# A change to a kernel

A Trainium2 kernel in Tile. Each change is traced through the code before it is run; then its result is given, and at the end why.

## The inputs

From the reference program:

~~~python
D_MODEL = 1024
BATCH = 1
SEQ = 512
DEPTH = 1
N_META = 16
BLOCK = 128
PAD = BLOCK - N_META
WINDOW = 128
A_HEADS = 8
A_KV_HEADS = 2
A_HEAD_DIM = 64
B_HEADS = 8
B_HEAD_DIM = 64
B_Q_RANK = 256
B_KV_RANK = 128
IDX_HEADS = 4
IDX_DIM = 64
TOPK_MAX = 256
N_BUCKETS = 32
MAX_DISTANCE = 128
TOTAL_HEADS = A_HEADS + B_HEADS
D_FF = -(-8 * D_MODEL // (3 * 256)) * 256
EPS = 1e-6
NEG = -1e30
IN_WIDTHS = (A_HEADS * A_HEAD_DIM, A_KV_HEADS * A_HEAD_DIM, A_KV_HEADS * A_HEAD_DIM,
             B_Q_RANK, B_KV_RANK, IDX_HEADS * IDX_DIM, IDX_DIM, IDX_HEADS, 2 * D_MODEL)
IN_SPLITS = tuple(sum(IN_WIDTHS[:i + 1]) for i in range(len(IN_WIDTHS) - 1))
D_IN = sum(IN_WIDTHS)
HEAD_DIM = 64
A_HEADS_2 = D_MODEL // 256
A_V_DIM = 2 * HEAD_DIM
A_WIDTH = A_HEADS_2 * A_V_DIM
B_HEADS_2 = D_MODEL // 128
B_KV_HEADS = max(1, B_HEADS_2 // 4)
B_GROUP = B_HEADS_2 // B_KV_HEADS
B_WIDTH = B_HEADS_2 * HEAD_DIM
D_FF_2 = -(-8 * D_MODEL // (3 * 256)) * 256
VA_W = A_WIDTH
def setup_inputs(seed=0):
    out = dict(first_inputs(seed))
    for name, value in second_inputs(seed + 1).items():
        if name != "x":
            out[name + "_2"] = value
    return out
def setup_inputs(seed=0):
    import zlib
    import numpy as np
    out = dict(_drawn_inputs(seed))
    spreads = {}
    factors = {'b_gates': 8.0,
     'q_norm_g': 8.0,
     'kv_norm_g': 4.826,
     'idx_k_ln_g': 3.27,
     'idx_k_ln_b': 5.704,
     'sinks': 8.0,
     'norm_mix_2': 3.536,
     'lambda_q1_2': 8.0,
     'lambda_k1_2': 3.091,
     'subln_gain_2': 6.679,
     'sink_logits_2': 64.0,
     'norm_ffn_2': 4.061,
     'norm_final_2': 8.052,
     'lambda_q2_2': 8.0,
     'lambda_k2_2': 8.0}
    for name, (base, spread) in spreads.items():
        noise = np.random.default_rng([zlib.crc32(name.encode()), seed]).standard_normal(out[name].shape)
        drawn = base * np.exp(spread * noise) if base else spread * noise
        out[name] = jnp.asarray(drawn.astype(out[name].dtype))
    for name, factor in factors.items():
        out[name] = (out[name] * factor).astype(out[name].dtype)
    return out
~~~

## The kernel

This version passes the check below. Parts that the changes do not touch are left out, as marked.

~~~python
import math
from contextlib import ExitStack
import concourse.bass as bass
import concourse.tile as tile
from concourse import mybir
from concourse.masks import make_identity
from concourse._compat import with_exitstack
F32 = mybir.dt.float32
F16 = mybir.dt.float16
BF16 = mybir.dt.bfloat16
AF = mybir.ActivationFunctionType
ALU = mybir.AluOpType
AX = mybir.AxisListType
PSUM = bass.MemoryType.PSUM
DRAM = bass.MemoryType.DRAM
P = 128
T = 512
NM = 16
NR = 4
MC = NM * NR
NT = T + MC
D = 1024
KD = D // P
# ... lines 24 to 27 left out
FILL = -3e38
TAKEN = -3.4e38
UNTAKEN = -3.35e38
# ... lines 31 to 40 stand in the diff
        self.load_ahead, self.split_after = load_ahead, split_after
        self.staged, self.ready, self.nl, self.ns, self.at = {}, {}, 0, 0, 0
    def add(self, parts, kt, cols, lo="v", pieces=1, dst=None):
        self.specs.append((parts, kt, cols, lo, pieces, dst))
    def load(self, piece=None):
        n = self.nl
        parts, kt, cols, _, pieces, _ = self.specs[n]
# ... lines 48 to 58 left out
    def split(self):
        n = self.ns
        while self.nl <= n:
            self.load()
        _, kt, cols, lo_engine, pieces, dst = self.specs[n]
        m = kt * cols
        st = self.staged.pop(n)
        if dst is None:
            hi = self.pool.tile([P, 2048], F16, tag="whi", name=f"whi{n}")
            lo = self.pool.tile([P, 2048], BF16, tag="wlo", name=f"wlo{n}")
        else:
            hi, lo = dst()
        eng = self.nc.vector if lo_engine == "v" else self.nc.gpsimd
        self.ready[n] = tuple(x[:, :m].rearrange("p (k c) -> p k c", k=kt) for x in (hi, lo))
        self.ns += 1
        def piece(e):
            c = slice(e * m // pieces, (e + 1) * m // pieces)
            self.nc.scalar.copy(hi[:, c], st[:, c])
            eng.tensor_sub(lo[:, c], st[:, c], hi[:, c])
        if pieces > 1:
            return piece
        piece(0)
# ... lines 81 to 93 left out
        self.todo = []
# ... lines 95 to 105 left out
def together(main, beside=()):
# ... lines 107 to 114 left out
    for _ in g:
        pass
@with_exitstack
def two_blocks(ctx: ExitStack, tc: tile.TileContext, a: dict, out: bass.AP, dbg=None):
    nc = tc.nc
    pe, act, dve, pool = nc.tensor, nc.scalar, nc.vector, nc.gpsimd
    const = ctx.enter_context(tc.tile_pool(name="const", bufs=1))
    wpool = ctx.enter_context(tc.tile_pool(name="w", bufs=3))
    big = ctx.enter_context(tc.tile_pool(name="big", bufs=1))
    tmp = ctx.enter_context(tc.tile_pool(name="tmp", bufs=3))
    sm = ctx.enter_context(tc.tile_pool(name="sm", bufs=4))
    psum = ctx.enter_context(tc.tile_pool(name="psum", bufs=2, space=PSUM))
    dram = ctx.enter_context(tc.tile_pool(name="dram", bufs=1, space=DRAM))
    PS_BUFS = {"mm": 2, "sc": 3, "tp": 2, "pv": 1}
    def bank(tag, name):
        return psum.tile([P, 512], F32, tag=tag, name=name, bufs=PS_BUFS[tag])
    turn = [0]
    def wide(name):
        turn[0] += 1
        return bank(("mm", "sc", "mm", "sc", "sc", "tp", "tp")[turn[0] % 7], name)
    def dump(name, t):
        if dbg is not None and name in dbg:
            nc.sync.dma_start(dbg[name], t)
    w_in, w_in2 = a["w_in"], a["w_in_2"]
    later = Later()
    W = Weights(nc, wpool, later, load_ahead=3, split_after=SPLIT_AFTER)
    def cols(src, c0, n, kt=KD, lo="v", **more):
# ... lines 142 to 147 left out
    cols(w_in, 768, 256, lo="p")
# ... lines 149 to 191 left out
                t = [big.tile([P, 4096], F16, tag="oTh", name="keep1h"), big.tile([P, 4096], BF16, tag="oTl", name="keep1l")]
# ... lines 193 to 201 left out
    gcol = const.tile([P, sum(n for _, n in COLS) + 16], F32, name="gcol")
    NCOL = sum(n for _, n in COLS)
# ... lines 204 to 206 left out
    mT = ep.tile([P, 2, KD, MC], F32, name="mT")
# ... lines 208 to 212 left out
    col, r0 = {}, 0
    for name, n in COLS:
        col[name] = r0
        r0 += n
    ident = const.tile([P, P], F32, name="ident")
# ... lines 218 to 220 left out
    mhalf = const.tile([P, 8], F32, name="mhalf")
    dve.memset(mhalf, -0.5)
    act.activation(sm.tile([P, 8], F32, tag="rs", name="first"), mhalf, AF.Square)
    def gc(name, k=0):
# ... lines 225 to 233 stand in the diff
    relb = const.tile([33, 16], F32, name="relb")
    def small_inputs():
        nc.sync.dma_start(bc, a["l_rows"].partition_broadcast(P))
        nc.sync.dma_start(hmask, a["c_hmask"])
        nc.sync.dma_start(relb[0:32, :], a["rel_bias"])
        nc.sync.dma_start(oh, a["c_onehot"])
        pool.memset(relb[32:33, :], 1.0)
# ... lines 241 to 249 stand in the diff
            dve.tensor_tensor_reduce(out=lj, in0=lv[:, 2 * j, :], in1=lv[:, 2 * j + 1, :], scale=1.0, scalar=0.0,
                                     op0=ALU.mult, op1=ALU.add, accum_out=ls[:, j : j + 1])
# ... lines 252 to 255 left out
    rv = dram.tile([8, 2, 384], F32, name="rv")
    def bias_rows():
        for j in range(2):
            pr = bank("sc", f"prv{j}")
# ... lines 260 to 264 left out
        t = sm.tile([P, 8], F32, tag="rs", name="rs")
# ... lines 266 to 269 left out
        pr = bank("sc", "spread")
# ... lines 271 to 275 left out
    def ssq_cols(parts, n, pr=None, c0=0):
        pr = bank("sc", "ssq") if pr is None else pr
# ... lines 278 to 282 left out
    def mm3(ps, l, r, start, stop):
        pe.matmul(ps, l[0], r[0], start=start, stop=False)
        pe.matmul(ps, l[0], r[1], start=False, stop=False)
        pe.matmul(ps, l[1], r[0], start=False, stop=stop)
    def gemm(ps, w, c0, x, kt=KD, m=P, k0=0, first=True, last=True):
# ... lines 288 to 292 left out
    def gemm_nat(ps, w, c0, n, x, kt=KD):
# ... lines 294 to 297 left out
    def split(hi, lo, src, scale=None, hi_eng="a", lo_eng="v"):
        if scale is None:
            (act.copy if hi_eng == "a" else dve.tensor_copy)(hi, src)
            (dve if lo_eng == "v" else pool).tensor_sub(lo, src, hi)
        else:
            act.activation(hi, src, AF.Copy, scale=scale)
            dve.scalar_tensor_tensor(lo, src, scale, hi, op0=ALU.mult, op1=ALU.subtract)
    def t512(name, w=T):
        return tmp.tile([P, w], F32, tag="t", name=name, bufs=5)
    def split_q(dst, h0, ps, R, c, c1=None):
# ... lines 308 to 313 left out
        hi = tmp.tile([P, T], F16, tag="qh", name="qh", bufs=2)
        lo = tmp.tile([P, T], F16, tag="ql", name="ql", bufs=2)
# ... lines 316 to 321 left out
    KW = NM + T
    def split_k(kd, kl, h0, j, ps, psm, R, dup_lo=False):
# ... lines 324 to 335 left out
    def feat(hi, lo, c0=0, n=T):
# ... lines 337 to 339 left out
    W.at = 1
# ... lines 341 to 345 left out
    for k in range(KD):
# ... lines 347 to 356 left out
        for m in range(2):
            mm3(piq[m], tuple(z[:, k, m * P : m * P + P] for z in wiq), (xh[:, k, 0:T], xl[:, k, 0:T]), k == 0, k == KD - 1)
    sms = const.tile([P, 2, MC], F32, name="sms")
    mg = t512("mg").rearrange("p (k c) -> p k c", c=MC)
# ... lines 361 to 368 stand in the diff
        dve.reduce_sum(sms[:, j, :], sqm[j].rearrange("p (c k) -> p c k", k=KD), axis=AX.X)
    def x_norm():
        pr = ssq_cols([acc], 4)
# ... lines 372 to 376 left out
    def x_spread():
        spread(R1[:, 0:T], rn1, range(4))
        spread(R1[:, T:NT], rn1, [4])
    later(2000, x_norm)
    later(4500, x_spread)
# ... lines 382 to 389 stand in the diff
    iqs = ap.tile([P, 4, T], F16, tag="qs", name="iqs")
# ... lines 391 to 397 stand in the diff
    lnst = ap.tile([P, 4, 5], F32, name="lnst")
    dve.memset(ikn, 0.0)
    dve.memset(lnst, 0.0)
    wn = W.next()
# ... lines 402 to 411 stand in the diff
        m = MC if t == 4 else P
        pnat.append(bank(tag, f"nat{t}"))
        run(gemm_nat(pnat[t][:m, 0:196], wn, 0, 196, feat(xh, xl, t * P, m)))
    def nat_out(t):
        m = MC if t == 4 else P
        ps = pnat[t]
        r = rn1[:m, t : t + 1]
        act.activation(ikn[:m, t, 0, :], ps[:m, 128:192], AF.Copy, scale=r, accum_out=lnst[:m, 0, t : t + 1])
        if t < 4:
            dve.tensor_scalar(iwn[:, t, :], ps[:, 192:196], r, 1.0 / 16, op0=ALU.mult, op1=ALU.mult)
            split(vAh[:, t, :], vAl[:, t, :], ps[:, 0:128], r)
        else:
            vm = t512("vmA")[:MC, 0:P]
            dve.tensor_scalar_mul(vm, ps[:m, 0:128], r)
            expand(vAxh, vAxl, vm.rearrange("p (n d) -> p n d", n=2).unsqueeze(2).to_broadcast([MC, 2, 4, 64]),
                   2, 4, "vAx")
    for t, tag in enumerate(("sc", "tp", "tp", "pv")):
        nat(t, tag)
    later.flush()
    for t in range(4):
        nat_out(t)
# ... lines 433 to 442 left out
    rstd_of(lnst[:, 3, :], lnst[:, 2, :], 5, 64)
# ... lines 444 to 451 stand in the diff
        for t in range(4):
            pe.transpose(pik[:, t * P : (t + 1) * P], ikn[:, t].rearrange("p a d -> p (a d)"), ident)
        act.activation(ikv[:, NM:], pik, AF.Identity, scale=gc("ln_g"), bias=gc("ln_b"))
        pim = bank("tp", "pim")
        pe.transpose(pim[:, 0:NM], ikn[0:NM, 4].rearrange("p a d -> p (a d)"), ident[:NM, :NM])
        act.activation(ikv[:, 0:NM], pim[:, 0:NM], AF.Identity, scale=gc("ln_g"), bias=gc("ln_b"))
        act.copy(ikh, ikv)
        dve.tensor_sub(ikl, ikv, ikh)
# ... lines 460 to 467 left out
    def index_scores():
        for i in range(4):
            wd = NM + P * (i + 1)
            sc = ap.tile([P, wd], F32, name=f"sel{i}")
# ... lines 472 to 489 left out
    def select():
        for i in range(4):
# ... lines 492 to 495 left out
            if i == 0:
                neg = t512("selneg")[:, :wd]
                act.mul(neg, sc[:, ::-1], -1.0)
                sc = neg
# ... lines 500 to 512 left out
    kdA = ap.tile([P, 2, KW], F16, name="kdA")
# ... lines 514 to 531 stand in the diff
        ps = bank("mm", "ak")
        yield from gemm(ps, w, 0, xf)
        psm = bank("sc", "akm")
# ... lines 535 to 538 left out
        ps = bank("mm", "bkv")
# ... lines 540 to 546 left out
        def norm():
            pr = ssq_cols([cS], 5)
# ... lines 549 to 562 left out
    def both(*gens):
        for g in gens:
            yield from g
# ... lines 566 to 569 left out
    class Unit:
# ... lines 571 to 619 stand in the diff
        act.copy(hi, pv)
        dve.tensor_sub(lo, pv, hi)
    def pause(cost):
        yield cost
    def slots(units, fill, fill_total, beside=(), gap=None):
        cost = [0.0 if u is None else u.cost for u in units]
        total = sum(cost) * 1.0
        n = len(units)
# ... lines 628 to 664 stand in the diff
    def scoresA(u):
# ... lines 666 to 689 stand in the diff
                          lambda h: tuple(z[:, g, h, :] for z in (vAxh, vAxl)), 2 * g, u.i)
    kdB = ap.tile([P, 8, KW], F16, name="kdB")
# ... lines 692 to 698 stand in the diff
    def proj_B():
# ... lines 700 to 711 left out
    def proj_kvB():
# ... lines 713 to 720 left out
        for t in range(5):
            m = MC if t == 4 else P
            ps = bank("mm", f"vB{t}")
            yield from gemm_nat(ps[:m], wkv, 512, 512, feat(ch.unsqueeze(1), cl.unsqueeze(1), t * P, m), kt=1)
            if t < 4:
                split(vBh[:, t, :], vBl[:, t, :], ps, rnc[:, t : t + 1])
# ... lines 727 to 737 stand in the diff
            ps = bank("mm", f"qB{m}")
            yield from gemm(ps, w, m * P, feat(bqh, bql), kt=2)
            split_q(qsB, 2 * m, ps, Rq, -0.125)
# ... lines 741 to 750 left out
    biasA = bias
    later.flush()
    qsB = biasB = None
    def scoresB(u):
        i, g = u.i, u.g
        u.name = f"B{i}{g}"
# ... lines 757 to 773 stand in the diff
            if far:
                qk(psf[:, :far], qsB, hh, i, kh, kl, 0, far, hh % 2)
            if wd > 512:
                psn, at = bank("sc", f"sBn{u.name}{h}"), 0
# ... lines 778 to 793 stand in the diff
                          lambda h: tuple(z[:, g, h, :] for z in (vBxh, vBxl)), 4 + 2 * g, u.i)
    turned = []
    def turn_to_B():
# ... lines 797 to 800 left out
        biasB = ap.tile([P, 8, 256], F32, tag="bias", name="biasB")
        load_bias(biasB, 1)
        run(proj_qB(qsB))
        turned.append(1)
    def fillB():
# ... lines 806 to 813 stand in the diff
        left = 12e3
# ... lines 815 to 835 left out
        mh = fp.tile([P, KD, T], F16, tag="mxh", name=f"mh{base}")
        ml = fp.tile([P, KD, T], BF16, tag="mxl", name=f"ml{base}")
# ... lines 838 to 860 left out
    def squares(acc, k, src, scale=None):
# ... lines 862 to 873 left out
        hi = big.tile([P, KD, NT], F16, tag="oph", name=hname + "h")
        lo = big.tile([P, KD, NT], BF16, tag="opl", name=hname + "l")
# ... lines 876 to 915 left out
        h, hi, lo, acc = mix_out(mixed, res, scaled, "h" + name, gname)
# ... lines 917 to 936 left out
        ps = [wide(f"dn{m + j}") for j in range(2)]
# ... lines 938 to 954 left out
    def both_norms():
        pr = ssq_cols(s1, 4)
        ssq_cols(s2, 4, pr, 4)
        t = sm.tile([P, 8], F32, tag="rs", name="rsy")
# ... lines 959 to 964 left out
# ... lines 965 to 970 stand in the diff
    a2 = tc.tile_pool(name="att2", bufs=1)
    ap = a2.__enter__()
    oTh = big.tile([P, 8, T], F16, tag="oTh", name="oTh2")
    oTl = big.tile([P, 8, T], BF16, tag="oTl", name="oTl2")
    zf, zmeta = feat(zh, zl), feat(zh, zl, T, MC)
    R2t = R2[:, 0:T]
    cdist = ap.tile([P, 4, KW], F32, name="cdist")
# ... lines 978 to 981 left out
    kdD = ap.tile([P, 2, KW], F16, name="kdD")
# ... lines 983 to 989 stand in the diff
    nsD = ap.tile([P, 8], F32, name="nsD")
    for h in range(8):
        pool.memset(nsD[:, h : h + 1], 1.0 / slopeD[h])
    pool.tensor_mul(nsD, nsD, nsink[:, 1, :])
    def proj_D():
# ... lines 995 to 1011 left out
        ps = bank("mm", "kb")
# ... lines 1013 to 1018 left out
        for t in range(5):
# ... lines 1020 to 1024 left out
            else:
                vm = t512("vmD")[:MC, 0:P]
# ... lines 1027 to 1030 left out
    def scoresD(u):
        i, g = u.i, u.g
        u.name = f"D{i}{g}"
# ... lines 1034 to 1045 stand in the diff
            else:
                qk(ps[:, 0:NM], qsD, hh, i, kdD[:, g], klD[:, g], 0, NM, hh % 2)
# ... lines 1048 to 1062 stand in the diff
                          lambda h: tuple(z[:, g, h, :] for z in (vDxh, vDxl)), 4 + 2 * g, u.i)
    qsC = ap.tile([P, 8, T], F16, name="qsC")
    kdC = ap.tile([P, 8, KW], F16, name="kdC")
# ... lines 1066 to 1072 stand in the diff
            w = W.next()
            for m in range(2):
                ps = bank("mm", f"ka{c}{m}")
# ... lines 1076 to 1080 left out
        for c in range(2):
            w = W.next()
            for t in range(5):
# ... lines 1084 to 1089 left out
                else:
                    vm = t512(f"vmC{c}")[:MC, 0:256]
# ... lines 1092 to 1095 left out
        for c in range(2):
            w = W.next()
            for m in range(2):
                ps = bank("mm", f"qa{c}{m}")
# ... lines 1100 to 1106 stand in the diff
    def scoresC(u):
# ... lines 1108 to 1119 stand in the diff
            ps = [bank("sc", f"sC{u.name}{e}{b}") for b in range(2)]
# ... lines 1121 to 1171 stand in the diff
    dump("oTh2", oTh)
# ... lines 1173 to 1180 left out
    nc.sync.dma_start(g3, a["norm_final_2"].partition_broadcast(P))
    hn = [fp.tile([P, 4, 512], F32, tag=g, name=f"hn{g}") for g in ("mxh", "mxl")]
    for t in range(4):
        for j in range(2):
            pt = bank("tp", f"ht{t}{j}")
            for k in range(4):
                pe.transpose(pt[:, k * P : (k + 1) * P], h3[:, 4 * j + k, t * P : (t + 1) * P], ident)
            act.copy(hn[j][:, t, :], pt)
    ssq = sm.tile([P, 8], F32, tag="ssq", name="ssqf")
    def plus(t, j, po):
# ... lines 1191 to 1195 left out
    po = [bank(tag, f"fo0{t}") for t, tag in enumerate(("mm", "mm", "sc", "pv"))]
    wk = []
    for k0 in range(0, KF, 4):
        w = W.next()
        wk.append(W.next())
        for k in range(min(4, KF - k0)):
            f = k0 + k
            for t in range(4):
                mm3(po[t], x_t(t)(f), tuple(z[:, k, :] for z in w), f == 0, f == KF - 1)
    for t in range(4):
        plus(t, 0, po[t])
    rf = sm.tile([P, 4], F32, tag="rn", name="rf", bufs=4)
    ov = out.rearrange("(t p) d -> p t d", p=P)
    for t in range(4):
        po = bank(("sc", "tp")[t % 2], f"fo1{t}")
        for f in range(KF):
            mm3(po, x_t(t)(f), tuple(z[:, f % 4, :] for z in wk[f // 4]), f == 0, f == KF - 1)
        plus(t, 1, po)
        s2t = ssq[:, 2 * t : 2 * t + 1]
# ... lines 1215 to 1230 left out
    one = (bucket[None] == np.arange(32)[:, None]) & (d >= 0)
# ... lines 1232 to 1237 left out
    hmask = (np.arange(MC)[:, None] // NM == np.arange(NR)).astype(np.float32)
# ... lines 1239 to 1251 left out
def _arrays(inputs):
# ... lines 1253 to 1264 left out
    meta = [np.asarray(inputs[n]).T.reshape(KD, P, NM) for n in ("meta_tokens", "meta_tokens_2")]
    meta = np.stack([np.concatenate([m] * NR, axis=2) for m in meta])
    got["l_meta"] = np.ascontiguousarray(meta.transpose(2, 0, 1, 3))
    rows = []
    for name, n in COLS:
# ... lines 1270 to 1273 left out
            v = flat(name)
# ... lines 1275 to 1281 stand in the diff
    import concourse.bacc as bacc
    from concourse.bass_utils import run_bass_kernel_spmd
# ... lines 1284 to 1292 left out
~~~

## The check

Each version is built for the chip and then run in the instruction-level simulator with its race detector on. The run must end, and the outputs must be finite and agree with the reference within bounds. A version can fail by a data race, a semaphore race, a deadlock, NaN or inf, wrong values, a read of memory that it has not written, or a refusal by the build. The simulator fills memory that was never written with NaN and refuses most reads of bytes that still belong to an earlier tile. Tile gives a tile its slot at its first write; tiles of one tag take their slots in the order in which the code first writes them, while other ready work may be reordered; a deadlock over slots is found when the kernel is built.

## Change 1, to the kernel above

~~~diff
--- before.py
+++ after.py
@@ -31,10 +31,15 @@
 ACT_SCALE = 0.0625
 NGATE = 4
 COLS = [("attn_norm_g", 8), ("final_norm_g", 8), ("norm_mix_2", 8), ("ffn_norm_g", 8), ("norm_ffn_2", 8), ("b_gates", 16),
-        ("q_norm_g", 2), ("kv_norm_g", 1), ("subln_gain_2", 1), ("ln_g", 1), ("ln_b", 1)]
-PAUSE = 600.0
+        ("q_norm_g", 2), ("kv_norm_g", 1), ("ln_g", 1), ("ln_b", 1)]
+PAUSE = 3000.0
 SPLIT_AFTER = 2500.0
-TOPK_RATE = 0.7
+TOPK_RATE = 0.6
+NP = 2
+NS = 2
+ND = 4
+LAG = 2
+SHARE = 0.7
 class Weights:
     def __init__(self, nc, pool, later, load_ahead, split_after):
         self.nc, self.pool, self.later, self.specs = nc, pool, later, []
@@ -225,9 +230,9 @@
         c = col[name] + k
         return gcol[:, c : c + 1]
     col["g12"] = NCOL
-    col["subln"] = NCOL + 8
-    NB = 16 + 4 * 64
+    NB = 16 + 4 * 64 + P
     bc = const.tile([P, NB], F32, name="bc")
+    gsub = bc[:, 16 + 256 :]
     nsink = const.tile([P, 2, 8], F32, name="nsink")
     hmask = const.tile([MC, NR], F32, name="hmask")
     lam = const.tile([P, 1], F32, name="lam")
@@ -241,9 +246,9 @@
     def small_work():
         pool.tensor_mul(gcol[:, NCOL : NCOL + 8], gcol[:, col["final_norm_g"] : col["final_norm_g"] + 8],
                         gcol[:, col["norm_mix_2"] : col["norm_mix_2"] + 8])
-        pool.tensor_scalar(gcol[:, NCOL + 8 : NCOL + 9], gc("subln_gain_2"), 0.8, 1.0, op0=ALU.mult, op1=ALU.mult)
+        pool.tensor_scalar(gsub, gsub, 0.8, 1.0, op0=ALU.mult, op1=ALU.mult)
         pool.tensor_scalar(nsink.rearrange("p a h -> p (a h)"), bc[:, 0:16], -1.0, 1.0, op0=ALU.mult, op1=ALU.mult)
-        lv = bc[:, 16:].rearrange("p (j d) -> p j d", j=4)
+        lv = bc[:, 16 : 16 + 256].rearrange("p (j d) -> p j d", j=4)
         ls = sm.tile([P, 4], F32, tag="ls", name="ls")
         for j in range(2):
             lj = t512(f"lj{j}")[:, 0:64]
@@ -361,8 +366,6 @@
     c = col["attn_norm_g"]
     dve.tensor_mul(mg, mT[:, 0], gcol[:, c : c + KD].unsqueeze(2).to_broadcast([P, KD, MC]))
     split(xh[:, :, T:NT], xl[:, :, T:NT], mg)
-    m2T = const.tile([P, KD, MC], F32, name="m2T")
-    pool.tensor_copy(m2T, mT[:, 1])
     sqm = [t512(f"sqm{j}") for j in range(2)]
     for j in range(2):
         act.activation(sqm[j].rearrange("p (c k) -> p k c", k=KD), mT[:, j], AF.Square)
@@ -382,8 +385,8 @@
     early.__exit__(None, None, None)
     a1 = tc.tile_pool(name="att1", bufs=1)
     ap = a1.__enter__()
-    oh = ap.tile([33, 2, 384], F32, tag="p", name="oh", bufs=2)
-    rvs = ap.tile([8, 2, 384], F32, tag="p", name="rvs", bufs=2)
+    oh = ap.tile([33, 2, 384], F32, tag="p", name="oh", bufs=NP)
+    rvs = ap.tile([8, 2, 384], F32, tag="p", name="rvs", bufs=NP)
     small_inputs()
     oTh = big.tile([P, 8, T], F16, tag="oTh", name="oTh1")
     oTl = big.tile([P, 8, T], BF16, tag="oTl", name="oTl1")
@@ -391,7 +394,7 @@
     xf = feat(xh, xl)
     vAh = ap.tile([P, 4, P], F16, name="vAh")
     vAl = ap.tile([P, 4, P], BF16, name="vAl")
-    vAxh = ap.tile([MC, 2, 4, 64], F16, name="vAxh")
+    vAxh = ap.tile([P, 2, 4, 64], F16, name="vAxh")
     vAxl = ap.tile([MC, 2, 4, 64], BF16, name="vAxl")
     ikn = tmp.tile([P, 5, 2, 64], F32, tag="kv", name="ikn", bufs=2)
     iwn = ap.tile([P, 4, 4], F32, name="iwn")
@@ -402,10 +405,12 @@
     def expand(hi, lo, v, n, nh, name):
         t = tmp.tile([MC, T], F32, tag="t", name=name, bufs=5)
         d = v.shape[-1]
-        tv = t[: hi.shape[0], : n * nh * d].rearrange("p (n h d) -> p n h d", n=n, h=nh)
-        r = hi.shape[0]
+        r = lo.shape[0]
+        tv = t[:r, : n * nh * d].rearrange("p (n h d) -> p n h d", n=n, h=nh)
         dve.tensor_mul(tv, v, hmask[:r, 0:nh].unsqueeze(1).unsqueeze(3).to_broadcast([r, n, nh, d]))
+        hi, twin = hi[:r], hi[r : 2 * r]
         act.copy(hi, tv)
+        nc.sync.dma_start(twin, hi)
         dve.tensor_sub(lo, tv, hi)
     pnat = []
     def nat(t, tag):
@@ -444,8 +449,8 @@
     lnr = lnst[:, 3, :].unsqueeze(2).to_broadcast([P, 5, 64])
     dve.tensor_mul(ikn[:, :, 1, :], ikn[:, :, 0, :], lnr)
     dve.tensor_copy(ikn[:, :, 0, :], ikn[:, :, 1, :])
-    ikh = ap.tile([P, KW], F16, name="ikh")
-    ikl = ap.tile([P, KW], F16, name="ikl")
+    ikh = ap.tile([P, 2 * T], F16, tag="th", name="ikh", bufs=ND)[:, 0:KW]
+    ikl = ap.tile([P, 2 * T], F16, tag="tl", name="ikl", bufs=ND)[:, 0:KW]
     def index_keys():
         ikv = tmp.tile([P, KW], F32, tag="kv", name="ikv", bufs=2)
         pik = bank("tp", "pik")
@@ -514,18 +519,20 @@
     klA = ap.tile([P, 2, KW], F16, name="klA")
     bias = ap.tile([P, 8, 256], F32, tag="bias", name="biasA")
     def load_bias(t, j):
-        st = ap.tile([P, 8, 256], F32, tag="p", name=f"bs{j}", bufs=2)
-        nc.sync.dma_start(st, bass.AP(tensor=rv.tensor, offset=rv.offset + j * 384, ap=[[1, P], [768, 8], [1, 256]]))
-        dve.tensor_copy(t, st[:, :, ::-1])
+        for c in range(2):
+            st = ap.tile([P, 4, 256], F32, tag="p", name=f"bs{j}{c}", bufs=NP)
+            nc.sync.dma_start(st, bass.AP(tensor=rv.tensor, offset=rv.offset + j * 384 + c * 4 * 768,
+                                          ap=[[1, P], [768, 4], [1, 256]]))
+            dve.tensor_copy(t[:, 4 * c : 4 * c + 4, :], st[:, :, ::-1])
     xmeta = feat(xh, xl, T, NM)
     R1t = R1[:, 0:T]
-    cS = ap.tile([P, NT], F32, name="cS")
+    cS = ap.tile([P, NT], F32, tag="cS", name="cS")
     ch = ap.tile([P, NT], F16, name="ch")
     cl = ap.tile([P, NT], BF16, name="cl")
     rnc = ap.tile([P, 5], F32, name="rnc")
     rnq = ap.tile([P, 4], F32, name="rnq")
     Rc = ap.tile([P, NT], F32, name="Rc")
-    Rq = ap.tile([P, T], F32, name="Rq")
+    Rq = ap.tile([P, NT], F32, tag="cS", name="Rq")[:, 0:T]
     dve.memset(rnc, 0.0)
     def proj_ak():
         w = W.next()
@@ -571,49 +578,63 @@
         pass
     def smalls(name, n=4):
         return sm.tile([P, n], F32, tag="s4", name=name, bufs=12)
-    def transposed(u, chunks, nh):
-        u.t = []
-        per = 4 // nh
-        todo = [c for c in chunks if c[1] == P]
-        for n in range(0, len(todo), per):
-            pt = bank("tp", f"pt{u.name}_{n}")
-            group = todo[n : n + per]
-            for e, (c0, _) in enumerate(group):
-                for h in range(nh):
-                    pe.transpose(pt[:, (e * nh + h) * P : (e * nh + h + 1) * P], u.p[:, h, c0 : c0 + P], ident)
-                    yield 53.0 * 2
-            wd = len(group) * nh * P
-            hi = u.pool.tile([P, 512], F16, tag="pth", name=f"pth{u.name}_{n}", bufs=5)
-            lo = u.pool.tile([P, 512], BF16, tag="ptl", name=f"ptl{u.name}_{n}", bufs=5)
-            split(hi[:, :wd], lo[:, :wd], pt[:, :wd])
-            for e in range(len(group)):
-                u.t.append(tuple(z[:, e * nh * P : (e + 1) * nh * P].rearrange("p (h q) -> p h q", h=nh) for z in (hi, lo)))
-        u.tm = None
+    def pair_rows(u, j):
+        return u.pool.tile([P, 2, 530], F32, tag="p", name=f"p{u.name}{j}", bufs=NP)
+    def parts_of(u, j):
+        w = 2 * u.nb * P
+        hi = u.pool.tile([P, 1024], F16, tag="sh", name=f"sh{u.name}{j}", bufs=NS)
+        lo = u.pool.tile([P, 1024], BF16, tag="sl", name=f"sl{u.name}{j}", bufs=NS)
+        return hi[:, :w], lo[:, :w]
+    def keys_first(u, hi, lo, j):
+        n = 2 * u.nb
+        t = []
+        for x, dt, tag in ((hi, F16, "th"), (lo, BF16, "tl")):
+            d = u.pool.tile([P, 8, P], dt, tag=tag, name=f"{tag}{u.name}{j}", bufs=ND)
+            nc.sync.dma_start_transpose(d[:, :n, :], x)
+            t.append(d)
+        u.t.append(t)
+    def meta_first(u, pm, r):
+        s_ = u.pool.tile([P, P], F16, tag="pm", name=f"pm{u.name}", bufs=2)
+        if 2 * r < P:
+            pool.memset(s_[:, 2 * r :], 0.0)
+        split(s_[:, :r], s_[:, r : 2 * r].bitcast(BF16), pm)
+        t = u.pool.tile([P, P], F16, tag="tm", name=f"tm{u.name}", bufs=3)
+        nc.sync.dma_start_transpose(t.unsqueeze(1), s_)
+        u.tm = (t[:r], t[r : 2 * r].bitcast(BF16))
+    def finish(u, p, den, j):
+        rd = smalls(f"rd{u.name}{j}", 2)
+        dve.reciprocal(rd, den)
+        hi, lo = parts_of(u, j)
+        m = NM if u.meta else 0
+        w = u.nb * P
+        for e in range(2):
+            row, h, c = p[:, e, m : m + w], hi[:, e * w : e * w + w], rd[:, e : e + 1]
+            act.activation(h, row, AF.Copy, scale=c)
+            dve.scalar_tensor_tensor(lo[:, e * w : e * w + w], row, c, h, op0=ALU.mult, op1=ALU.subtract)
+        keys_first(u, hi, lo, j)
         if u.meta:
-            r = nh * NM
-            pt = bank("tp", f"ptm{u.name}")
-            pe.transpose(pt[:r, 0:P], u.pm[:, :r], ident)
-            yield 107.0
-            hi = u.pool.tile([64, P], F16, tag="pmh", name=f"pmh{u.name}", bufs=3)
-            lo = u.pool.tile([64, P], BF16, tag="pml", name=f"pml{u.name}", bufs=3)
-            split(hi[:r], lo[:r], pt[:r, 0:P])
-            u.tm = (hi[:r], lo[:r])
+            if j == 0:
+                u.pmf = u.pool.tile([P, 4, NM], F32, tag="pmf", name=f"pmf{u.name}", bufs=2)
+            dve.tensor_mul(u.pmf[:, 2 * j : 2 * j + 2, :], p[:, :, 0:NM], rd.unsqueeze(2).to_broadcast([P, 2, NM]))
+            if j == 1:
+                meta_first(u, u.pmf.rearrange("p h c -> p (h c)"), 64)
     def values(u, v, vx, dst_pair, i):
         po = bank("pv", f"po{u.name}")
         for pr in range(2):
             o = po[:, pr * P : (pr + 1) * P]
             steps = []
-            for n, t in enumerate(u.t):
-                steps.append([(v(n, 2 * pr + h), tuple(z[:, 2 * pr + h, :] for z in t)) for h in range(2)])
-            if u.tm is not None:
-                steps.append([(vx(2 * pr + h), u.tm) for h in range(2)])
+            for n in range(u.nb):
+                l = [v(n, 2 * pr + h) for h in range(2)]
+                r = [tuple(z[:, h * u.nb + n, :] for z in u.t[pr]) for h in range(2)]
+                steps += [[(l[h][x], r[h][y]) for h in range(2)] for x, y in ((0, 0), (0, 1), (1, 0))]
+            if u.meta:
+                (mh, ml), x = u.tm, [vx(2 * pr + h) for h in range(2)]
+                steps += [[(x[h][0][:64], mh) for h in range(2)], [(x[h][0][64:], ml) for h in range(2)],
+                          [(x[h][1], mh) for h in range(2)]]
             for n, st in enumerate(steps):
-                for b, (x, y) in enumerate(((0, 0), (0, 1), (1, 0))):
-                    for h in range(2):
-                        l, r = st[h]
-                        pe.matmul(o[h * 64 : h * 64 + 64], l[x], r[y], start=n == 0 and b == 0,
-                                  stop=n == len(steps) - 1 and b == 2)
-                    yield 55.0
+                for h in range(2):
+                    pe.matmul(o[h * 64 : h * 64 + 64], *st[h], start=n == 0, stop=n == len(steps) - 1)
+                yield 55.0
         hi = oTh[:, dst_pair : dst_pair + 2, i * P : (i + 1) * P]
         lo = oTl[:, dst_pair : dst_pair + 2, i * P : (i + 1) * P]
         pv = po[:, 0 : 2 * P].rearrange("p (a q) -> p a q", a=2)
@@ -628,37 +649,19 @@
         def stage(s, name):
             if 0 <= s < n and units[s] is not None:
                 yield from getattr(units[s], name)(units[s])
-        for s in range(n + 3):
-            est = [0.0 if not 0 <= e < n else cost[e] for e in (s, s - 1, s - 2)]
+        for s in range(n + LAG):
+            est = [0.0 if not 0 <= e < n else cost[e] for e in (s, s - LAG)]
             if 0 <= s < n and units[s] is None:
                 gap()
-            main = [(stage(s, "scores"), 0.3 * est[0] + 1),
-                    (both(pause(PAUSE), stage(s - 3, "back"), stage(s - 2, "values"), stage(s - 1, "trans")),
-                     0.35 * (est[1] + est[2]) + PAUSE)]
-            part = fill_total * (0.3 * est[0] + 0.35 * (est[1] + est[2])) / total
+            main = [(stage(s, "scores"), 0.5 * est[0] + 1), (both(pause(PAUSE), stage(s - LAG, "values")), 0.5 * est[1] + PAUSE)]
+            part = fill_total * (SHARE * est[0] + (1 - SHARE) * est[1]) / total
             together(main, [(f, max(part * share, 1.0)) for f, share in fill] + [(b, max(part * r, 1.0)) for b, r in beside])
-    def finish(u, h, den, on_act=False):
-        rd = smalls(f"rd{u.name}{h}", 1)
-        dve.reciprocal(rd, den[:, h : h + 1])
-        row = u.p[:, h, : u.w]
-        if on_act:
-            act.activation(row, row, AF.Copy, scale=rd)
-        else:
-            dve.tensor_scalar_mul(row, row, rd)
-        if h == 3:
-            meta_columns(u, 4)
-    def meta_columns(u, nh):
-        if u.meta:
-            u.pm = u.pool.tile([P, 64], F32, tag="pm", name=f"pm{u.name}", bufs=2)
-            dve.tensor_copy(u.pm[:, : nh * NM].rearrange("p (h c) -> p h c", h=nh), u.p[:, 0:nh, 0:NM])
-    def nothing(u):
-        return iter(())
-    def unit_list(order, cost, scores, trans, values, back=nothing):
+    def unit_list(order, cost, scores, values):
         us = []
         for i, g in order:
             u = Unit()
             u.i, u.g, u.pool, u.cost = i, g, ap, cost(i)
-            u.scores, u.trans, u.values, u.back = scores, trans, values, back
+            u.scores, u.values, u.t = scores, values, []
             us.append(u)
         return us
     ALL = [(i, g) for i in range(4) for g in range(2)]
@@ -666,24 +669,25 @@
         i, g = u.i, u.g
         u.name = f"A{i}{g}"
         u.meta = i == 0
-        u.w = wd = NM + P if i == 0 else 2 * P
+        u.nb = 1 if i == 0 else 2
+        wd = NM + P if i == 0 else 2 * P
         c0 = 0 if i == 0 else NM + P * (i - 1)
-        u.p = p = ap.tile([P, 4, 530], F32, tag="p", name=f"p{u.name}", bufs=2)
         nm, den = smalls(f"nm{u.name}"), smalls(f"den{u.name}")
-        pool.tensor_copy(p[:, :, wd : wd + 1], nsink[:, 0, 4 * g : 4 * g + 4].unsqueeze(2))
         for h in range(4):
-            hh = 4 * g + h
+            hh, e = 4 * g + h, h % 2
+            if e == 0:
+                p = pair_rows(u, h // 2)
+                pool.tensor_copy(p[:, :, wd : wd + 1], nsink[:, 0, hh : hh + 2].unsqueeze(2))
             ps = bank("sc", f"sA{u.name}{h}")
             qk(ps[:, :wd], qsA, hh, i, kdA[:, g], klA[:, g], c0, wd, hh % 2)
             yield 2 * wd / 2.4
-            dve.tensor_tensor_reduce(out=p[:, h, :wd], in0=ps[:, :wd], in1=biasA[:, hh, 256 - wd :], scale=1.0,
+            dve.tensor_tensor_reduce(out=p[:, e, :wd], in0=ps[:, :wd], in1=biasA[:, hh, 256 - wd :], scale=1.0,
                                      scalar=nsink[:, 0, hh : hh + 1], op0=ALU.add, op1=ALU.min,
                                      accum_out=nm[:, h : h + 1])
-            act.activation(p[:, h, : wd + 1], p[:, h, : wd + 1], AF.Exp, scale=-1.0, bias=nm[:, h : h + 1],
+            act.activation(p[:, e, : wd + 1], p[:, e, : wd + 1], AF.Exp, scale=-1.0, bias=nm[:, h : h + 1],
                            accum_out=den[:, h : h + 1])
-            finish(u, h, den, True)
-    def transA(u):
-        yield from transposed(u, [(NM, P)] if u.i == 0 else [(0, P), (P, P)], 4)
+            if e:
+                finish(u, p, den[:, h - 1 : h + 1], h // 2)
     def valuesA(u):
         g, t0 = u.g, max(u.i - 1, 0)
         yield from values(u, lambda n, h: tuple(z[:, t0 + n, g * 64 : g * 64 + 64] for z in (vAh, vAl)),
@@ -692,7 +696,7 @@
     klB = ap.tile([P, 4, KW], F16, name="klB")
     vBh = ap.tile([P, 4, T], F16, name="vBh")
     vBl = ap.tile([P, 4, T], BF16, name="vBl")
-    vBxh = ap.tile([MC, 2, 4, 64], F16, name="vBxh")
+    vBxh = ap.tile([P, 2, 4, 64], F16, name="vBxh")
     vBxl = ap.tile([MC, 2, 4, 64], BF16, name="vBxl")
     bq = ap.tile([P, 4, T], F16, tag="bm", name="bq")
     bqh, bql = bq[:, 0:2, :], bq[:, 2:4, :].bitcast(BF16)
@@ -727,11 +731,7 @@
             else:
                 vm = t512("vmB")[:MC]
                 dve.tensor_scalar_mul(vm, ps[:m], rnc[:m, 4:5])
-                vv = t512("vmBx")[:MC].rearrange("p (n h d) -> p n h d", n=2, h=4)
-                dve.tensor_mul(vv, vm.rearrange("p (n h d) -> p n h d", n=2, h=4),
-                               hmask.unsqueeze(1).unsqueeze(3).to_broadcast([MC, 2, 4, 64]))
-                act.copy(vBxh, vv)
-                dve.tensor_sub(vBxl, vv, vBxh)
+                expand(vBxh, vBxl, vm.rearrange("p (n h d) -> p n h d", n=2, h=4), 2, 4, "vBx")
     def proj_qB(qsB):
         w = W.next()
         for m in range(4):
@@ -757,17 +757,19 @@
         while i not in selected:
             next(topk)
         u.meta = True
-        u.w = wd = NM + P * (i + 1)
+        u.nb = i + 1
+        wd = NM + P * (i + 1)
         near = NM + P if i == 0 else 2 * P
         far = wd - near
         sc = sel[i]
         bm = ap.tile([P, 4, 256], F32, tag="bm", name=f"bm{u.name}")
         pool.tensor_add(bm[:, :, :near], biasB[:, 4 * g : 4 * g + 4, 256 - near :],
                         sc[:, far:wd].unsqueeze(1).to_broadcast([P, 4, near]))
-        u.p = p = ap.tile([P, 4, 530], F32, tag="p", name=f"p{u.name}", bufs=2)
         nm, den, nf = smalls(f"nm{u.name}"), smalls(f"den{u.name}"), smalls(f"nf{u.name}")
         for h in range(4):
-            hh = 4 * g + h
+            hh, e = 4 * g + h, h % 2
+            if e == 0:
+                p = pair_rows(u, h // 2)
             kh, kl = kdB[:, hh], klB[:, hh // 2]
             psf = psn = bank("sc", f"sB{u.name}{h}")
             at = far
@@ -778,16 +780,15 @@
             qk(psn[:, at : at + near], qsB, hh, i, kh, kl, far, near, hh % 2)
             yield 2 * wd / 2.4
             if far:
-                dve.tensor_tensor_reduce(out=p[:, h, :far], in0=psf[:, :far], in1=sc[:, :far], scale=1.0, scalar=3e38,
+                dve.tensor_tensor_reduce(out=p[:, e, :far], in0=psf[:, :far], in1=sc[:, :far], scale=1.0, scalar=3e38,
                                          op0=ALU.add, op1=ALU.min, accum_out=nf[:, h : h + 1])
-            dve.tensor_tensor_reduce(out=p[:, h, far:wd], in0=psn[:, at : at + near], in1=bm[:, h, :near], scale=1.0,
+            dve.tensor_tensor_reduce(out=p[:, e, far:wd], in0=psn[:, at : at + near], in1=bm[:, h, :near], scale=1.0,
                                      scalar=nf[:, h : h + 1] if far else 3e38, op0=ALU.add, op1=ALU.min,
                                      accum_out=nm[:, h : h + 1])
-            act.activation(p[:, h, :wd], p[:, h, :wd], AF.Exp, scale=-1.0, bias=nm[:, h : h + 1],
+            act.activation(p[:, e, :wd], p[:, e, :wd], AF.Exp, scale=-1.0, bias=nm[:, h : h + 1],
                            accum_out=den[:, h : h + 1])
-            finish(u, h, den)
-    def transB(u):
-        yield from transposed(u, [(NM + c * P, P) for c in range(u.i + 1)], 4)
+            if e:
+                finish(u, p, den[:, h - 1 : h + 1], h // 2)
     def valuesB(u):
         g = u.g
         yield from values(u, lambda n, h: tuple(z[:, n, (4 * g + h) * 64 : (4 * g + h + 1) * 64] for z in (vBh, vBl)),
@@ -806,8 +807,8 @@
         while not turned:
             yield 500
         yield from gates(8 - NGATE, 2 * NGATE, xf, R1t)
-    unitsA = unit_list(ALL, lambda i: 2500.0 if i == 0 else 3500.0, scoresA, transA, valuesA)
-    unitsB = unit_list(ALL, lambda i: 1900.0 + 1500.0 * i, scoresB, transB, valuesB)
+    unitsA = unit_list(ALL, lambda i: 2500.0 if i == 0 else 3500.0, scoresA, valuesA)
+    unitsB = unit_list(ALL, lambda i: 1900.0 + 1500.0 * i, scoresB, valuesB)
     def kv_and_gates():
         kv, g = proj_kvB(), gates(NGATE, 0, xf, R1t)
         yield next(kv)
@@ -965,6 +966,8 @@
     pool.tensor_copy(rn2[:MC, 4:5], rnm2)
     c = col["norm_mix_2"]
     mg = t512("mg2").rearrange("p (k c) -> p k c", c=MC)
+    m2T = t512("m2T").rearrange("p (k c) -> p k c", c=MC)
+    nc.sync.dma_start(m2T, a["l_meta"][:, 1])
     dve.tensor_mul(mg, m2T, gcol[:, c : c + KD].unsqueeze(2).to_broadcast([P, KD, MC]))
     split(zh[:, :, T:NT], zl[:, :, T:NT], mg)
     f1.__exit__(None, None, None)
@@ -983,7 +986,7 @@
     klD = ap.tile([P, 2, KW], F16, name="klD")
     vDh = ap.tile([P, 4, P], F16, name="vDh")
     vDl = ap.tile([P, 4, P], BF16, name="vDl")
-    vDxh = ap.tile([MC, 2, 4, 64], F16, name="vDxh")
+    vDxh = ap.tile([P, 2, 4, 64], F16, name="vDxh")
     vDxl = ap.tile([MC, 2, 4, 64], BF16, name="vDxl")
     slopeD = [2.0 ** -(h + 1) for h in range(8)]
     slopeC = [2.0 ** (-2 * (h + 1)) for h in range(4)]
@@ -1034,12 +1037,14 @@
         u.meta = True
         b0, b1 = max(i - 1, 0), min(i + 2, 4)
         n = P * (b1 - b0)
-        u.w = wd = NM + n
-        u.p = p = ap.tile([P, 4, 530], F32, tag="p", name=f"p{u.name}", bufs=2)
+        u.nb = b1 - b0
+        wd = NM + n
         nm, den = smalls(f"nm{u.name}"), smalls(f"den{u.name}")
         win = cwin[:, 0 if i == 0 else 1, 0:wd]
         for h in range(4):
-            hh = 4 * g + h
+            hh, e = 4 * g + h, h % 2
+            if e == 0:
+                p = pair_rows(u, h // 2)
             ps = bank("sc", f"sD{u.name}{h}")
             if i < 2:
                 qk(ps[:, :wd], qsD, hh, i, kdD[:, g], klD[:, g], 0, wd, hh % 2)
@@ -1048,15 +1053,14 @@
                 qk(ps[:, NM:wd], qsD, hh, i, kdD[:, g], klD[:, g], NM + P * b0, n, hh % 2)
             yield 2 * wd / 2.4
             sl = slopeD[hh]
-            pool.tensor_scalar(p[:, h, wd : wd + 1], nsD[:, hh : hh + 1], sl, 1.0, op0=ALU.mult, op1=ALU.mult)
-            dve.tensor_tensor_reduce(out=p[:, h, :wd], in0=ps[:, :wd], in1=win, scale=sl,
+            pool.tensor_scalar(p[:, e, wd : wd + 1], nsD[:, hh : hh + 1], sl, 1.0, op0=ALU.mult, op1=ALU.mult)
+            dve.tensor_tensor_reduce(out=p[:, e, :wd], in0=ps[:, :wd], in1=win, scale=sl,
                                      scalar=nsink[:, 1, hh : hh + 1], op0=ALU.add, op1=ALU.min,
                                      accum_out=nm[:, h : h + 1])
-            act.activation(p[:, h, : wd + 1], p[:, h, : wd + 1], AF.Exp, scale=-1.0, bias=nm[:, h : h + 1],
+            act.activation(p[:, e, : wd + 1], p[:, e, : wd + 1], AF.Exp, scale=-1.0, bias=nm[:, h : h + 1],
                            accum_out=den[:, h : h + 1])
-            finish(u, h, den)
-    def transD(u):
-        yield from transposed(u, [(NM + c * P, P) for c in range((u.w - NM) // P)], 4)
+            if e:
+                finish(u, p, den[:, h - 1 : h + 1], h // 2)
     def valuesD(u):
         g, t0 = u.g, max(u.i - 1, 0)
         yield from values(u, lambda n, h: tuple(z[:, t0 + n, g * 64 : g * 64 + 64] for z in (vDh, vDl)),
@@ -1066,7 +1070,7 @@
     klC = ap.tile([P, 4, KW], F16, name="klC")
     vCh = ap.tile([P, 4, T], F16, name="vCh")
     vCl = ap.tile([P, 4, T], BF16, name="vCl")
-    vCxh = ap.tile([2 * NM, 2, 2, P], F16, name="vCxh")
+    vCxh = ap.tile([4 * NM, 2, 2, P], F16, name="vCxh")
     vCxl = ap.tile([2 * NM, 2, 2, P], BF16, name="vCxl")
     def proj_C():
         for c in range(2):
@@ -1100,7 +1104,7 @@
                 yield from gemm(ps, w, m * P, zf)
                 h = 2 * c + m
                 split_q(qsC, 2 * h, ps, R2t, -0.125 / slopeC[h])
-    unitsD = unit_list(ALL, lambda i: 4400.0 if i in (0, 3) else 5900.0, scoresD, transD, valuesD)
+    unitsD = unit_list(ALL, lambda i: 4400.0 if i in (0, 3) else 5900.0, scoresD, valuesD)
     fillC = proj_C()
     slots(unitsD, [(fillC, 1.0)], 72e3)
     run(fillC)
@@ -1108,12 +1112,15 @@
         i, g = u.i, u.g
         u.name = f"C{i}{g}"
         u.meta = True
-        u.w = KW
-        u.p = p = ap.tile([P, 4, 530], F32, tag="p", name=f"p{u.name}", bufs=2)
+        u.nb = 4
+        pp = []
         nm, den, nf = smalls(f"nm{u.name}"), smalls(f"den{u.name}"), smalls(f"nf{u.name}")
         half = 272
         for e in range(4):
             h, s_ = e % 2, e // 2
+            if h == 0:
+                pp.append(pair_rows(u, s_))
+            p = pp[s_]
             hd = 2 * g + h
             sub = 2 * hd + s_
             sl = slopeC[hd]
@@ -1121,51 +1128,57 @@
             qk(ps[0][:, :half], qsC, sub, i, kdC[:, sub], klC[:, hd], 0, half, s_)
             qk(ps[1][:, : KW - half], qsC, sub, i, kdC[:, sub], klC[:, hd], half, KW - half, s_)
             yield 2 * KW / 2.4
-            dve.tensor_tensor_reduce(out=p[:, e, :half], in0=ps[0][:, :half], in1=cdist[:, i, :half], scale=sl,
+            dve.tensor_tensor_reduce(out=p[:, h, :half], in0=ps[0][:, :half], in1=cdist[:, i, :half], scale=sl,
                                      scalar=3e38, op0=ALU.add, op1=ALU.min, accum_out=nf[:, e : e + 1])
-            dve.tensor_tensor_reduce(out=p[:, e, half:KW], in0=ps[1][:, : KW - half], in1=cdist[:, i, half:], scale=sl,
+            dve.tensor_tensor_reduce(out=p[:, h, half:KW], in0=ps[1][:, : KW - half], in1=cdist[:, i, half:], scale=sl,
                                      scalar=nf[:, e : e + 1], op0=ALU.add, op1=ALU.min, accum_out=nm[:, e : e + 1])
-            act.activation(p[:, e, :KW], p[:, e, :KW], AF.Exp, scale=-1.0, bias=nm[:, e : e + 1],
+            act.activation(p[:, h, :KW], p[:, h, :KW], AF.Exp, scale=-1.0, bias=nm[:, e : e + 1],
                            accum_out=den[:, e : e + 1])
         rd = smalls(f"rd{u.name}")
         dve.reciprocal(rd, den)
         dve.tensor_scalar_mul(rd[:, 2:4], rd[:, 2:4], lam)
+        hi, lo = parts_of(u, 0)
+        p, q = pp
         for h in range(2):
-            dve.tensor_scalar_mul(p[:, 2 + h, :KW], p[:, 2 + h, :KW], rd[:, 2 + h : 3 + h])
-            dve.scalar_tensor_tensor(p[:, h, :KW], p[:, h, :KW], rd[:, h : h + 1], p[:, 2 + h, :KW], op0=ALU.mult,
+            dve.tensor_scalar_mul(q[:, h, :KW], q[:, h, :KW], rd[:, 2 + h : 3 + h])
+            dve.scalar_tensor_tensor(p[:, h, :KW], p[:, h, :KW], rd[:, h : h + 1], q[:, h, :KW], op0=ALU.mult,
                                      op1=ALU.subtract)
-        meta_columns(u, 2)
-    def transC(u):
-        yield from transposed(u, [(NM + c * P, P) for c in range(4)], 2)
+            c = slice(T * h, T * h + T)
+            split(hi[:, c], lo[:, c], p[:, h, NM:KW])
+        keys_first(u, hi, lo, 0)
+        u.pmf = u.pool.tile([P, 4, NM], F32, tag="pmf", name=f"pmf{u.name}", bufs=2)
+        dve.tensor_copy(u.pmf[:, 0:2, :], p[:, :, 0:NM])
+        meta_first(u, u.pmf[:, 0:2, :].rearrange("p h c -> p (h c)"), 32)
     def valuesC(u):
         i, g = u.i, u.g
         po = bank("pv", f"po{u.name}")
         for h in range(2):
             o = po[:, h * P : (h + 1) * P]
             hd = 2 * g + h
-            steps = [(tuple(z[:, h, :] for z in t), tuple(z[:, n, hd * P : (hd + 1) * P] for z in (vCh, vCl)))
-                     for n, t in enumerate(u.t)]
-            steps.append((u.tm, tuple(z[:, g, h, :] for z in (vCxh, vCxl))))
-            for n, (l, r) in enumerate(steps):
-                mm3(o, l, r, n == 0, n == len(steps) - 1)
+            for n in range(4):
+                mm3(o, tuple(z[:, 4 * h + n, :] for z in u.t[0]),
+                    tuple(z[:, n, hd * P : (hd + 1) * P] for z in (vCh, vCl)), n == 0, False)
                 yield 160.0
-        u.yn = yn = ap.tile([P, 2, P], F32, tag="yn", name=f"yn{u.name}", bufs=2)
+            (mh, ml), r = u.tm, 2 * NM
+            pe.matmul(o, mh, vCxh[:r, g, h, :], start=False, stop=False)
+            pe.matmul(o, ml, vCxh[r : 2 * r, g, h, :], start=False, stop=False)
+            pe.matmul(o, mh, vCxl[:, g, h, :], start=False, stop=True)
+            yield 160.0
+        yn = ap.tile([P, 2, P], F32, tag="yn", name=f"yn{u.name}", bufs=2)
         sq = smalls(f"sqC{u.name}")
         for h in range(2):
             act.activation(yn[:, h, :], po[:, h * P : (h + 1) * P], AF.Square, accum_out=sq[:, h : h + 1])
         rs = smalls(f"rsC{u.name}")
         rstd_of(rs[:, 0:2], sq[:, 0:2], 2, P)
         for h in range(2):
-            dve.tensor_scalar_mul(yn[:, h, :], po[:, h * P : (h + 1) * P], rs[:, h : h + 1])
-    def backC(u):
-        i, g, yn = u.i, u.g, u.yn
-        pt = bank("tp", f"yt{u.name}")
-        for h in range(2):
-            pe.transpose(pt[:, h * P : (h + 1) * P], yn[:, h, :], ident)
-        yield 214.0
-        split(oTh[:, 2 * g : 2 * g + 2, i * P : (i + 1) * P], oTl[:, 2 * g : 2 * g + 2, i * P : (i + 1) * P],
-              pt[:, 0 : 2 * P].rearrange("p (a q) -> p a q", a=2), gcol[:, col["subln"] : col["subln"] + 1])
-    unitsC = unit_list(ALL, lambda i: 4600.0, scoresC, transC, valuesC, backC)
+            dve.scalar_tensor_tensor(yn[:, h, :], po[:, h * P : (h + 1) * P], rs[:, h : h + 1], gsub, op0=ALU.mult,
+                                     op1=ALU.mult)
+        yh = ap.tile([P, 2 * P], F16, tag="yh", name=f"yh{u.name}", bufs=2)
+        yl = ap.tile([P, 2 * P], BF16, tag="yl", name=f"yl{u.name}", bufs=2)
+        split(yh, yl, yn.rearrange("p h d -> p (h d)"))
+        for dst, src in ((oTh, yh), (oTl, yl)):
+            nc.sync.dma_start_transpose(dst[:, 2 * g : 2 * g + 2, i * P : (i + 1) * P], src)
+    unitsC = unit_list(ALL, lambda i: 4600.0, scoresC, valuesC)
     fillG = gates(8, 16, zf, R2t)
     slots(unitsC, [(fillG, 1.0)], 83e3)
     run(fillG)
@@ -1275,7 +1288,7 @@
         rows.append(v.reshape(n, P))
     got["l_cols"] = np.ascontiguousarray(np.concatenate(rows).T)
     got["l_rows"] = np.concatenate([flat(n) for n in ("sinks", "sink_logits_2", "lambda_q1_2", "lambda_k1_2",
-                                                      "lambda_q2_2", "lambda_k2_2")])
+                                                      "lambda_q2_2", "lambda_k2_2", "subln_gain_2")])
     got.update(_constants())
     return got
 def kernel(**inputs):
~~~

### Trace

1. The hunks, in order.
- Constants: `subln_gain_2` leaves `COLS`; new `NP = 2`, `NS = 2`, `ND = 4`, `LAG = 2`.
- `bc` grows by 128 columns; `gsub = bc[:, 272:]`, scaled by 0.8 in place; `lv` is bounded to 256 columns.
- `m2T` leaves `const` and is reloaded later by DMA into tag "t".
- `oh`, `rvs`: tag "p", `bufs=NP`.
- `vAxh`, `vBxh`, `vDxh` go to 128 partitions, `vCxh` to 64; `expand` copies `hi` into `twin` by DMA.
- `ikh`, `ikl` move into tags "th", "tl" (4 slots).
- `load_bias` loads two halves; `cS` and `Rq` share tag "cS".
- PE transposes give way to `pair_rows`, `parts_of`, `keys_first`, `meta_first` (DMA transposes; tags sh, sl, th, tl, pm, tm, pmf); `values` is rewritten.
- `slots` drops the trans and back stages; values run at `s - LAG`.
- scoresA/B/D/C use row pairs; `valuesC` transposes by DMA into `oTh`, `oTl`.
- Host: `l_rows` gains `subln_gain_2`.

2. `bc` width: 8 + 8 + 4·64 + 128 = 400 = `NB`. `gsub` is written by the `bc` DMA before the in-place scale. In `valuesC` the value dimension lies on the free axis of `po`, so a 128-wide row gain fits `yn[:, h, :]`.

3. `expand` for A: r = 64; `hi[:64]` is written by `act.copy`, `hi[64:128]` by the DMA. For C: `lo.shape[0]` = 32, twin = partitions 32..63 of a 64-partition tile. Both are in bounds, and same-dtype SBUF-to-SBUF DMA from Sync needs no cast.

4. `load_bias`, j = 1, c = 1: offset 384 + 3072, largest added index 127 + 3·768 + 255 = 2686, total 6142, inside 8·768 = 6144. `m2T` as [128, 8, 64] matches `l_meta[:, 1]`, written before `tensor_mul` reads it.

5. `meta_first`, r = 64: `s_[:, :64]` gets hi, `s_[:, 64:128]` gets lo as bf16 bits; after the transpose `mh` is partitions 0..63, `ml` 64..127. The matmul pair `(x[h][0][64:], ml)` starts both operands at 64, which the twin supplies. For C, r = 32: the memset covers columns 64..127, so the transpose reads no unwritten byte; `ml` and `vCxh[32:64]` both start at 32. The Trainium skill, DMA: Bandwidth & Descriptors, asks for a 2-byte dtype, an SBUF destination and the HWDGE queues; every `dma_start_transpose` here is F16 or BF16, from Sync alone, so one transposing stream exists. The page warns of two streams in flight; none is added.

6. Meta steps and PSUM. Is a write from rows 64..127 next to a write from rows 0..63 in one bank a conflict? In `values` the meta steps run, per pr: `(x[h][0][:64], mh)` for h = 0, 1 with K = 64 from partition 0; then `(x[h][0][64:], ml)` with K = 64 from partition 64; then `(x[h][1], mh)` from partition 0. All three write `o[h*64 : h*64+64]` of the one bank `po`. For h = 0 the first and second steps write partitions 0..63, the same columns, from row tiles 0 and 64, with one matmul (h = 1) of `values` between them.

7. The Trainium skill, TensorE: Matmul & The Clock Gate, states that the row tile is taken from the operands' start partition and that matmuls on different row groups run concurrently, starting a few ns apart. The Trainium skill, PSUM — Partial Sum Buffer, states that different row tiles cannot access one bank at the same time, that software must synchronise them, and that such writes to one bank × quadrant raise the collision error. Tile gives two TensorE instructions queue order only. No line puts a wait between these steps; `yield 55.0` only paces tracing. Before the change all three meta products read `u.tm` hi and lo from partition 0, so this pairing is new. The first occurrence is `valuesA` for unit A00 (`u.meta = i == 0`); it recurs for A01 and every B and D unit, and in `valuesC` with rows 0..31 against 32..63 on all 128 partitions of `o`, back to back. This is a PSUM bank conflict.

8. Slots of "th"/"tl", which would stop the build earlier. `ikh` holds one of 4 slots until `index_scores` has read it. A, B and D units write two tiles each. Step 0: A00 writes 2; step 1: A01 writes 2 (the fourth needs `ikh` released); step 2: scores of unit 2 write tiles 5 and 6, which need `values` of unit 0, traced in the same step after `pause(PAUSE)`. Those values need only PE, the "pv" bank and the ACT/DVE evacuation; their inputs come from step 0. Tile may reorder ready work, and `values(0)` depends on nothing from unit 2, so the slot frees. The blocked DMA holds "sh"/"sl" (2 slots), which holds "p", which holds later scores. When `index_scores` runs is in lines left out; if it finishes its reads independently of A units, no cycle forms.

9. "tm" has 3 slots: units s−2, s−1, s are live together, which fits. "pm" and "pmf" are released within the unit. "p": `scoresC` keeps both `pp` tiles live, exactly `NP` = 2; the next unit waits for their last reads, the `scalar_tensor_tensor` for `q`, and `split` and the `pmf` copy for `p`; `split` needs "sh" slots freed by earlier transposes. In `turn_to_B` the two `st` tiles each release after one copy.

10. Tag "cS" has one slot: `Rq` needs `cS` released. `cS` is used in `proj_ak`'s `norm`; `Rq` is written in `proj_B`. The write of `Rq` is left out. Likewise the tile behind `mT` and the body of `qk` are not printed.

11. Indices in `values`: `hi` holds head e at columns `e*w`, w = nb·128; the transpose gives block `h*nb + n`, read as `z[:, h * u.nb + n, :]`. For B, i = 3: n = 8 blocks, width 1024, equal to the tile. For A, i > 0, `m = 0`; for i = 0, `m = 16`, row 16..143, inside wd = 144. The sink column `wd` is written per pair before the Exp reads `wd + 1`. The scaled split `row*c - h` matches the former normalise-then-split. In C, `4*h + n` matches `T*h`. Destination `oTh[:, 2g:2g+2, i*128:(i+1)*128]` starts at multiples of 256 bytes, meeting the 32-byte alignment.

12. Space: "p" falls from 2·8480 to 2·4240 bytes; sh, sl add 8192, th, tl 16384, against 10240 removed for pth/ptl and savings in `ikh`, `ikl`, `Rq`, `m2T`. The total cannot be formed from the printed lines.

13. Weighing: values, bounds and initialisation close; a slot deadlock or a space refusal is possible only through unseen lines. The row-tile writes of steps 6 and 7 are printed, unguarded, and present on every schedule from unit A00 onward. The forecast is a data race through a PSUM bank conflict in the meta steps of `values`, with a pass as the main alternative should those writes be treated as ordered.

Verdict before the run: it fails with a data race (chance of passing: 35 in 100).

### Result

The version failed with a data race.

~~~text
PsumBankConflict: PSUM bank conflict (core 0): PE WRITE(poA00_1328) and the earlier PE WRITE(poA00_1328) both use PSUM bank 7, partitions 0-31, and nothing orders them: the earlier instruction is PE instruction #998 and engine PE is only synchronized with PE instructions through #952. PSUM collision: two Tensor Engine matmuls from different row tiles (stationary operands at SBUF partitions 0 and 64, tiling mode 64x64) write the same PSUM bank quadrant (partitions 0-63 and 0-63) without ordering. The PE array runs different row tiles of one tiling mode concurrently; on trn2 this is NRT error 1004 (PSUM_COLLISION) at 4 or more fp32 columns per matmul and silently wrong sums at 1-2 columns.
Prior Instruction I-1335 :  PE Matmult wait:S[DMAHW3_49]>=144 out=[dt.float32@poA00_1328_set:[[512, 64], [1, 128]]] in=[dt.float16@tmA00_1102_set:[[128, 64], [1, 128]], dt.float16@vAxh_244_set:[[512, 64], [1, 64]]] start_tensor_calc=False stop_tensor_calc=False tile_size=(64, 64) tile_position=(0, 0) ldweights=False 
Current Instruction I-1340 :  PE Matmult out=[dt.float32@poA00_1328_set:[[512, 64], [1, 128]]] in=[dt.bfloat16@tmA00_1102_set+8192:[[128, 64], [1, 128]], dt.float16@vAxh_244_set+32768:[[512, 64], [1, 64]]] start_tensor_calc=False stop_tensor_calc=False tile_size=(64, 64) tile_position=(64, 0) ldweights=False 
~~~

## Trying a fix

Steps 6 and 7 name it: I-1335 and I-1340 are the hi and lo products of A00, at row tiles 0 and 64 of bank 7. The repair tried removes the second row tile, 64 here and 32 in `valuesC`; one F16 product over `vAxh` and its twin does that.

~~~diff
--- before.py
+++ after.py
@@ -598,8 +598,8 @@
         if 2 * r < P:
             pool.memset(s_[:, 2 * r :], 0.0)
-        split(s_[:, :r], s_[:, r : 2 * r].bitcast(BF16), pm)
+        split(s_[:, :r], s_[:, r : 2 * r], pm)
         t = u.pool.tile([P, P], F16, tag="tm", name=f"tm{u.name}", bufs=3)
         nc.sync.dma_start_transpose(t.unsqueeze(1), s_)
-        u.tm = (t[:r], t[r : 2 * r].bitcast(BF16))
+        u.tm = (t[:r], t[: 2 * r])
     def finish(u, p, den, j):
         rd = smalls(f"rd{u.name}{j}", 2)
@@ -629,7 +629,6 @@
                 steps += [[(l[h][x], r[h][y]) for h in range(2)] for x, y in ((0, 0), (0, 1), (1, 0))]
             if u.meta:
-                (mh, ml), x = u.tm, [vx(2 * pr + h) for h in range(2)]
-                steps += [[(x[h][0][:64], mh) for h in range(2)], [(x[h][0][64:], ml) for h in range(2)],
-                          [(x[h][1], mh) for h in range(2)]]
+                (mh, mb), x = u.tm, [vx(2 * pr + h) for h in range(2)]
+                steps += [[(x[h][0], mb) for h in range(2)], [(x[h][1], mh) for h in range(2)]]
             for n, st in enumerate(steps):
                 for h in range(2):
@@ -1160,7 +1159,6 @@
                     tuple(z[:, n, hd * P : (hd + 1) * P] for z in (vCh, vCl)), n == 0, False)
                 yield 160.0
-            (mh, ml), r = u.tm, 2 * NM
-            pe.matmul(o, mh, vCxh[:r, g, h, :], start=False, stop=False)
-            pe.matmul(o, ml, vCxh[r : 2 * r, g, h, :], start=False, stop=False)
+            mh, mb = u.tm
+            pe.matmul(o, mb, vCxh[:, g, h, :], start=False, stop=False)
             pe.matmul(o, mh, vCxl[:, g, h, :], start=False, stop=True)
             yield 160.0
~~~

Every meta product now starts at partition 0: the joined one has K = 128, or 64 in C, over rows that the copy and the twin DMA fill. No tile grows. The low part in F16 loses at most about 3e-8 per probability, which the bounds should allow, though they are not printed. A slot deadlock would have stopped the build. A later fault in units B to C, hidden by the early stop, is the main risk. Chance of passing: 77 in 100.

The patched version passed the check.

The pass confirms that the joined F16 product removes row tile 64, within the bounds; the patched version was not run on a chip. The patch cures the fault, adds no order and keeps the twin. It gives up bf16's range for small low parts. The loss "at most about 3e-8 per probability" is too small: a low part from 2^-13 to 2^-12 rounds in F16 by up to 6e-8. The `valuesC` hunk was not tested alone.

## Why change 1 failed

The deciding rule is in the message and in the PSUM page cited in step 7: different row tiles of one tiling mode may not write one bank quadrant at once, and software must order them. Queue order does not do so. Before the change `u.tm` was `(hi[:r], lo[:r])`, so all three meta products used one row tile.

A chip would be harmed: with 128 columns per matmul, message and skill page both give error 1004.

The trace in hindsight. Steps 6 and 7 decided it, and they hold. One remark in step 10 is false: the tile behind `mT` is printed, `mT = ep.tile([P, 2, KD, MC], F32, name="mT")`; only its pool `ep` and its load are left out. The remark did not bear on the verdict. The result settles the doubts of steps 8, 10 and 12 about slots and space: the kernel was built and ran, so no slot deadlock and no space refusal occurred. Those three steps rested on left-out lines (`index_scores`, the uses of `cS` and `Rq`, the space total). The recurrences named in step 7, for A01, the B and D units and in `valuesC`, are not in the message, which reports unit A00 alone; the patched version does not have them.

To carry over. When a change moves a matmul's operands to a new start partition with K below 128, list the row tile of every matmul that writes the same PSUM bank. Two row tiles of one tiling mode writing one PSUM bank quadrant with only queue order between them can collide.
